# A change to a kernel

A Trainium2 kernel in Tile for eight cores. Each change is traced through the code before it is run; then its result is given, and at the end why.

## The inputs

From the reference program:

~~~python
D_MODEL = 1024
BATCH = 1
SEQ = 2048
DEPTH = 1
HEAD_DIM = 64
A_Q_HEADS = 8
A_KV_HEADS = 2
A_WINDOW = 128
B_GROUPS = ((128, 1), (512, 4), (2048, 16))
B_HEADS_PER_GROUP = 8
A_WIDTH = A_Q_HEADS * HEAD_DIM
B_WIDTH = B_HEADS_PER_GROUP * HEAD_DIM
N_BRANCHES = 2
N_BUCKETS = 32
MAX_DISTANCE = 1024
REL_HEADS = A_Q_HEADS + len(B_GROUPS) * B_HEADS_PER_GROUP
PROJ_SIZES = (A_WIDTH, A_KV_HEADS * HEAD_DIM, A_KV_HEADS * HEAD_DIM,
              len(B_GROUPS) * B_WIDTH, len(B_GROUPS) * B_WIDTH, len(B_GROUPS) * B_WIDTH,
              A_WIDTH, B_WIDTH, N_BRANCHES * D_MODEL)
IN_WIDTH = sum(PROJ_SIZES)
EPS = 1e-6
NEG_INF = -1e30
kernel_name = "hybrid_gated_window_dilated_attention_block"
_drawn_inputs = setup_float32
def setup_float32(seed: int = 0) -> dict:
    key = jax.random.key(0)
    ks = jax.random.split(key, 16)
    f32 = jnp.float32
    x = jax.random.normal(ks[0], (BATCH, SEQ, D_MODEL), f32)
    norm_gain = 1.0 + 0.02 * jax.random.normal(ks[1], (DEPTH, D_MODEL), f32)
    w_in = jax.random.normal(ks[2], (DEPTH, D_MODEL, IN_WIDTH), f32) * D_MODEL ** -0.5
    q_norm_a = 1.0 + 0.02 * jax.random.normal(ks[3], (DEPTH, HEAD_DIM), f32)
    k_norm_a = 1.0 + 0.02 * jax.random.normal(ks[4], (DEPTH, HEAD_DIM), f32)
    q_norm_b = 1.0 + 0.02 * jax.random.normal(ks[5], (DEPTH, HEAD_DIM), f32)
    k_norm_b = 1.0 + 0.02 * jax.random.normal(ks[6], (DEPTH, HEAD_DIM), f32)
    sink_a = 0.5 * jax.random.normal(ks[7], (DEPTH, A_Q_HEADS), f32)
    rel_bias = 0.5 * jax.random.normal(ks[8], (N_BUCKETS, REL_HEADS), f32)
    w_branch_a = jax.random.normal(ks[9], (DEPTH, A_WIDTH, D_MODEL), f32) * A_WIDTH ** -0.5
    w_branch_b = jax.random.normal(ks[10], (DEPTH, B_WIDTH, D_MODEL), f32) * B_WIDTH ** -0.5
    b_merge = 0.1 * jax.random.normal(ks[11], (DEPTH, N_BRANCHES, D_MODEL), f32)
    w_out = jax.random.normal(ks[12], (DEPTH, D_MODEL, D_MODEL), f32) * D_MODEL ** -0.5
    return {"x": x, "norm_gain": norm_gain, "w_in": w_in, "q_norm_a": q_norm_a,
            "k_norm_a": k_norm_a, "q_norm_b": q_norm_b, "k_norm_b": k_norm_b,
            "sink_a": sink_a, "rel_bias": rel_bias, "w_branch_a": w_branch_a,
            "w_branch_b": w_branch_b, "b_merge": b_merge, "w_out": w_out}
def setup_float32(seed=0):
    import zlib
    import numpy as np
    out = dict(_drawn_inputs(seed))
    spreads = {}
    factors = {'norm_gain': 8.0,
     'q_norm_a': 8.0,
     'k_norm_a': 8.0,
     'q_norm_b': 8.0,
     'k_norm_b': 8.0,
     'sink_a': 8.0,
     'rel_bias': 3.027,
     'b_merge': 8.0}
    for name, (base, spread) in spreads.items():
        noise = np.random.default_rng([zlib.crc32(name.encode()), seed]).standard_normal(out[name].shape)
        drawn = base * np.exp(spread * noise) if base else spread * noise
        out[name] = jnp.asarray(drawn.astype(out[name].dtype))
    for name, factor in factors.items():
        out[name] = (out[name] * factor).astype(out[name].dtype)
    return out
def setup_inputs():
    return {k: jnp.asarray(v).astype(jnp.bfloat16) for k, v in setup_float32(0).items()}
~~~

## The kernel

This version passes the check below.

~~~python
import math
import ml_dtypes
import numpy as np
import concourse.bass as bass
from concourse import mybir
from concourse.dve_ops import TENSOR_TENSOR_REDUCE, TENSOR_TENSOR_REDUCE_ADD_MIN
from concourse.libnrt import PhysicalAddress, get_dma_mask_from_physical
from concourse.masks import make_identity
from concourse.replica_groups import logical_to_physical_core_id
F32 = mybir.dt.float32
BF = mybir.dt.bfloat16
FH = mybir.dt.float16
AF = mybir.ActivationFunctionType
OP = mybir.AluOpType
AX = mybir.AxisListType
PSUM = bass.MemoryType.PSUM
DRAM = bass.MemoryType.DRAM
S = 2048
D = 1024
NT = 16
KD = 8
EPS = 1e-6
NEG = -1e30
ALL = [list(range(8))]
DIL = (1, 1, 4, 16)
HALF = (128, 64, 64, 64)
def input_shard_spec():
    return {"sink_a": (None, ("core_a", "core_b", "hbm"))}
def _bucket(rel):
    half = 16
    me = 8
    n = np.abs(rel)
    nf = np.maximum(n, me).astype(np.float32)
    large = me + (
        np.log(nf / np.float32(me)).astype(np.float32)
        / np.float32(math.log(1024 / me))
        * np.float32(half - me)
    ).astype(np.int32)
    large = np.minimum(large, half - 1)
    return (rel > 0).astype(np.int32) * half + np.where(n < me, n, large)
def _onehots():
    oh = np.zeros((33, 4, 512), np.float32)
    j = np.arange(512)
    rel = j - 255
    for g in range(4):
        ok = np.abs(rel) <= HALF[g]
        b = _bucket(rel * DIL[g])
        oh[b[ok], g, j[ok]] = 1.0
        oh[32, g, j[~ok]] = 1.0
    return oh.astype(ml_dtypes.bfloat16)
def kernel(tc, ins, outs):
    nc = tc.nc
    x = ins["x"]
    out = outs[0]
    w_in = ins["w_in"]
    pid = nc.partition_id()
    PE = nc.tensor
    oh_dram = nc.inline_tensor(_onehots(), name="bucket_onehot")
    from contextlib import ExitStack
    with ExitStack() as st:
        cst = st.enter_context(tc.tile_pool(name="cst", bufs=1))
        dram = st.enter_context(tc.tile_pool(name="dram", bufs=1, space=DRAM))
        wk = st.enter_context(tc.tile_pool(name="wk", bufs=2))
        pp = st.enter_context(tc.tile_pool(name="pp", bufs=2, space=PSUM))
        xn = cst.tile([128, 2, D], BF, name="xn", tag="wmg")
        po = nc.sync.snap(pid + 0)
        pa = nc.scalar.snap(pid + 0)
        for j, h, c in ((0, 0, 0), (0, 1, 3), (1, 0, 1), (1, 1, 2)):
            eng, o = (nc.scalar, pa) if h else (nc.sync, po)
            eng.dma_start(
                xn[64 * h : 64 * h + 64, j, :],
                x[0, c * 512 : (c + 1) * 512, :].rearrange("(s i) d -> i s d", i=64)[:, bass.ds(o, 1), :].rearrange(
                    "i s d -> i (s d)"))
        rows = cst.tile([32, 128], BF, name="rows")
        nc.vector.memset(rows[:], 0.0)
        nc.sync.dma_start(rows[0:8, :], ins["norm_gain"][0, :].rearrange("(k p) -> k p", p=128))
        wraw = cst.tile([128, KD, 768], BF, name="wraw", tag="w16a")
        hd = pid * 64
        def load_w(eng, slot, base, o, n):
            o = eng.snap(o)
            for g in range(n):
                eng.dma_start(
                    wraw[:, :, (slot + g) * 64 : (slot + g + 1) * 64],
                    w_in[0, :, base + 512 * g : base + 512 * g + 512][:, bass.ds(o, 64)].rearrange(
                        "(k p) c -> p k c", p=128),
                )
        load_w(nc.scalar, 0, 2304, hd, 3)
        load_w(nc.scalar, 3, 0, hd, 1)
        rbh = cst.tile([33, 4], BF, name="rbh")
        nc.vector.memset(rbh[:], NEG)
        nc.sync.dma_start(
            rbh[0:32, :], ins["rel_bias"][:, :].rearrange("b (g h) -> b g h", h=8)[:, :, bass.ds(po, 1)].rearrange(
                "b g h -> b (g h)"))
        oh = cst.tile([33, 4, 512], BF, name="oh", tag="yT")
        nc.sync.dma_start(oh[:], oh_dram[:, :, :])
        hTo = cst.tile([128, 4, 64, KD], FH, name="hTo", tag="hTo")
        hT = cst.tile([128, 4, 8, 64 * KD], FH, name="hT", tag="big")
        kvall = cst.tile([128, 2, 8, 256], FH, name="kvall", tag="yR")
        xst = ExitStack()
        cc = xst.enter_context(tc.collective(replica_groups=ALL, shared_outs=[hT[:], kvall[:]], sems=5))
        order = ExitStack()
        order.enter_context(tc.manual_schedule(engines={mybir.EngineType.Pool}))
        idf = cst.tile([128, 128], F32, name="idf")
        make_identity(nc, idf[:])
        idb = cst.tile([128, 128], BF, name="idb")
        nc.vector.tensor_copy(idb[:], idf[:])
        idh = cst.tile([128, 128], FH, name="idh")
        eye = nc.vector.tensor_copy(idh[:], idf[:])
        mhalf = cst.tile([128, 8], F32, name="mhalf")
        nc.gpsimd.memset(mhalf[:], -0.5)
        zer = cst.tile([128, 512], BF, name="zer")
        nc.vector.memset(zer[:], 0.0)
        qz = [cst.tile([128, S], FH, name=f"qz{g}") for g in range(4)]
        for g in range(4):
            lo = 64 if g in (0, 2) else 0
            (nc.vector if g < 2 else nc.gpsimd).memset(qz[g][lo : lo + 64, :], 0.0)
        warm = cst.tile([128, 1], F32, name="warm")
        nc.scalar.activation(warm[:], idf[:, 0:1], AF.Tanh)
        def warm_up(n):
            for i in range(n):
                wps = pp.tile([128, 512], F32, name="wps", tag="acc", bufs=1)
                PE.matmul(wps[:], idb[:], zer[:], start=True, stop=True)
        warm_up(6)
        gain = cst.tile([128, KD], F32, name="gain")
        so = cst.tile([128, 2], F32, name="so")
        ro = cst.tile([128, 2], F32, name="ro")
        xop = []
        def put_rows(c):
            j, h = ((0, 0), (1, 0), (1, 1), (0, 1))[c]
            return nc.vector.tensor_tensor(
                hTo[:, c, :, :].rearrange("p i k -> p k i"), xop[j][:, :, 64 * h : 64 * h + 64],
                gain[:].unsqueeze(2).to_broadcast([128, KD, 64]), op=OP.mult)
        for j in range(2):
            junk = wk.tile([128, D], BF, name="junk", tag="ptS")
            with tc.issue_after(eye.ins):
                nc.vector.custom_op(
                    TENSOR_TENSOR_REDUCE, out=junk[:], in0=xn[:, j, :], in1=xn[:, j, :],
                    s0=EPS, s1=1.0 / D, accum_out=so[:, j : j + 1])
            nc.gpsimd.tensor_tensor(ro[:, j : j + 1], so[:, j : j + 1], mhalf[:, 0:1], op=OP.pow)
            xh = wk.tile([128, D], FH, name="xh", tag="ptS")
            nc.vector.tensor_scalar_mul(xh[:], xn[:, j, :], ro[:, j : j + 1])
            ps = pp.tile([128, KD, 128], FH, name="xop", tag="tr")
            if j == 0:
                gps = pp.tile([128, 32], BF, name="gps", tag="acc", bufs=1)
                PE.transpose(gps[:], rows[:], idb[0:32, 0:32])
                nc.vector.tensor_copy(gain[:], gps[:, 0:8])
            for k in range(KD):
                lastp = PE.transpose(ps[:, k, :], xh[:, k * 128 : (k + 1) * 128], idh[:])
            xop.append(ps)
            if j == 0:
                put_rows(0)
        for c in range(1, 4):
            last = put_rows(c)
        def send_rows(c):
            inc = cc.remote_dma_broadcast_einops(
                hT[:, c], hTo[:, c].rearrange("p i k -> p (i k)"), remote_sem=cc.sems[c], repeat="R p f -> S p R f")
            cc.wait_inc(cc.sems[c], inc, acquire=[hT[:, c]])
        send_rows(0)
        kvw = cst.tile([128, KD, 256], BF, name="kvw")
        load_w(nc.gpsimd, 4, 768, hd, 3)
        nc.gpsimd.dma_start(kvw[:], w_in[0, :, 512:768].rearrange("(k p) c -> p k c", p=128))
        load_w(nc.gpsimd, 7, 3840, hd, 3)
        load_w(nc.gpsimd, 10, 5376, hd, 2)
        kvr = cst.tile([128, NT, 130], FH, name="kvr")
        kvs = cst.tile([128, 2, 2, 2, 64], FH, name="kvs")
        nc.gpsimd.memset(kvr[:, :, 128:129].bitcast(BF), 1.0)
        def own_kv():
            kvp = pp.tile([128, 2, 256], F32, name="kvp", tag="acc", bufs=1)
            for m in range(2):
                for k in range(KD):
                    lh = hTo[:, 2 * m : 2 * m + 2].rearrange("p c i k -> p (c i) k")[:, :, k]
                    PE.matmul(kvp[:, m, :], lh, kvw[:, k, :], start=(m == 0 and k == 0), stop=(k == KD - 1),
                              skip_group_check=True)
            sq = wk.tile([128, 512], F32, name="sq")
            sq3 = sq[:, 0:256].rearrange("p (m c) -> p m c", m=2)
            nc.scalar.activation(sq3, kvp[:, :, 0:128], AF.Square)
            s4 = wk.tile([128, 8], F32, name="s8")
            nc.vector.tensor_reduce(s4[:, 0:4], sq[:, 0:256].rearrange("p (h c) -> p h c", c=64), axis=AX.X, op=OP.add)
            nc.gpsimd.tensor_scalar(s4[:, 0:4], s4[:, 0:4], 1.0 / 64, EPS, op0=OP.mult, op1=OP.add)
            r4 = wk.tile([128, 8], F32, name="r8")
            nc.gpsimd.tensor_tensor(r4[:, 0:4], s4[:, 0:4], mhalf[:, 0:4], op=OP.pow)
            nc.scalar.activation(
                kvs[:, :, :, 1, :].bitcast(BF), kvp[:, :, 128:256].rearrange("p m (h c) -> p m h c", c=64), AF.Copy)
            nc.vector.tensor_tensor(
                kvs[:, :, :, 0, :], kvp[:, :, 0:128].rearrange("p m (h c) -> p m h c", c=64),
                r4[:, 0:4].rearrange("p (m h) -> p m h", m=2).unsqueeze(3).to_broadcast([128, 2, 2, 64]), op=OP.mult)
        def send_kv():
            inc = cc.remote_dma_broadcast_einops(
                kvall[:], kvs[:].rearrange("p m h x c -> p m (h x c)"), remote_sem=cc.sems[4], repeat="R p m f -> S p m R f")
            cc.wait_inc(cc.sems[4], inc, acquire=[kvall[:]])
        def take_kv():
            o = nc.s_assert_within(nc.gpsimd.snap(pid >> 2), 0, 1)
            for l in range(2):
                for u in range(2):
                    src = kvall[64 * l : 64 * l + 64].rearrange(
                        "p m (r u) (h f) -> p u (m r) h f", u=2, h=2)[:, u, :, bass.ds(o, 1), :]
                    nc.gpsimd.dma_start(
                        kvr[64 * u : 64 * u + 64, 8 * l : 8 * l + 8, 0:128], src.rearrange("p t h f -> p t (h f)"))
        def kvpos(t):
            return t // 4 % 2 * 8 + t // 8 * 4 + t % 4
        late = ExitStack()
        late.enter_context(tc.issue_after(last.ins))
        late.enter_context(tc.issue_after(lastp.ins))
        hTv = hT[:].rearrange("p c r (i k) -> p (c r i) k", k=KD)
        rows2 = cst.tile([32, 128], BF, name="rows2")
        nc.vector.memset(rows2[:], 0.0)
        nc.sync.dma_start(rows2[8:24, :], ins["b_merge"][0].rearrange("g d -> (g d)").rearrange("(k p) -> k p", p=128))
        for col, nm in enumerate(("q_norm_a", "q_norm_b", "k_norm_a", "k_norm_b")):
            nc.sync.dma_start(
                rows2[24 + col : 25 + col, :].rearrange("p (h c) -> p h c", h=2),
                ins[nm][0:1, :].unsqueeze(1).to_broadcast([1, 2, 64]))
        sink_b = cst.tile([128, 1], BF, name="sink_b")
        nc.vector.memset(sink_b[:], 0.0)
        nc.sync.dma_start(sink_b[:], ins["sink_a"][0:1, 0:1].to_broadcast([128, 1]))
        cols = cst.tile([128, 32], F32, name="cols")
        bm = cst.tile([128, 16], F32, name="bm")
        hg = cst.tile([128, 2], F32, name="hg")
        sink = cst.tile([128, 1], F32, name="sink")
        def columns():
            bps = pp.tile([128, 32], BF, name="bps", tag="acc", bufs=1)
            PE.transpose(bps[:], rows2[:], idb[0:32, 0:32])
            nc.vector.tensor_copy(cols[:], bps[:])
            nc.vector.tensor_scalar_mul(bm[:], cols[:, 8:24], 0.5)
            nc.vector.scalar_tensor_tensor(hg[:], cols[:, 24:26], 0.125, cols[:, 26:28], op0=OP.mult, op1=OP.mult)
        kT = cst.tile([128, 2, S], FH, name="kT", tag="kT")
        vs1 = cst.tile([128, 17, 66], BF, name="vs1")
        vs4 = cst.tile([128, 4, 5, 66], BF, name="vs4")
        vs16 = cst.tile([128, 16, 66], BF, name="vs16")
        nc.gpsimd.memset(vs1[:, :, 64:65], 1.0)
        nc.gpsimd.memset(vs4[:, :, :, 64:65], 1.0)
        nc.gpsimd.memset(vs16[:, :, 64:65], 1.0)
        nc.gpsimd.memset(vs1[64:128, 0, 0:65], 0.0)
        nc.gpsimd.memset(vs1[0:64, 16, 0:65], 0.0)
        nc.gpsimd.memset(vs4[64:128, :, 0, 0:65], 0.0)
        nc.gpsimd.memset(vs4[0:64, :, 4, 0:65], 0.0)
        vd = dram.tile([2, S, 64], BF, name="vd")
        sgT = cst.tile([128, 2, 8, 128], BF, name="sgT")
        ndt = cst.tile([128, 3, NT, 66], F32, name="ndt", tag="nd")
        comb = cst.tile([128, 3, NT, 66], F32, name="comb")
        nd = [ndt[:, g] for g in range(3)] + [comb[:, 2]]
        ndd = dram.tile([2, S, 66], F32, name="ndd")
        bias = [None] * 4
        def make_bias(g):
            bsk = dram.tile([128 * 512 + 512], BF, name=f"bsk{g}")
            lrep = wk.tile([128, 512], BF, name="lrep", tag="sb", bufs=4)
            nc.vector.tensor_copy(lrep[:], pls[g][:])
            nc.sync.dma_start(bsk[0 : 128 * 512].rearrange("(p j) -> p j", p=128), lrep[:])
            n = 384 if g == 0 else 256
            bt = cst.tile([128, n], BF, name=f"bias{g}")
            c0 = 255 - (128 if g == 0 else 64)
            src = bsk[c0 : c0 + 128 * 511].rearrange("(p j) -> p j", j=511)[:, 0:n]
            nc.sync.dma_start(bt[:], src)
            bias[g] = bt
        qns = {}
        sgs = {}
        def proj_phases(t):
            pq = pp.tile([128, 512], F32, name="pq", tag="pq")
            for k in range(KD):
                lh = hTv[:, t * 128 : (t + 1) * 128, k]
                mm = PE.matmul(pq[:, 0:448], lh, wraw[:, k, 0:448], start=(k == 0), stop=(k == KD - 1))
            sq = wk.tile([128, 512], F32, name="sq")
            nc.scalar.activation(sq[:, 0:448], pq[:, 0:448], AF.Square)
            s8 = wk.tile([128, 8], F32, name="s8")
            nc.vector.tensor_reduce(s8[:, 0:7], sq[:, 0:448].rearrange("p (h c) -> p h c", c=64), axis=AX.X, op=OP.add)
            nc.gpsimd.tensor_scalar(s8[:, 0:7], s8[:, 0:7], 1.0 / 64, EPS, op0=OP.mult, op1=OP.add)
            r8 = wk.tile([128, 8], F32, name="r8")
            nc.gpsimd.tensor_tensor(r8[:, 0:7], s8[:, 0:7], mhalf[:, 0:7], op=OP.pow)
            yield mm
            pv = pp.tile([128, 320], F32, name="pv", **(dict(tag="sc") if t in (1, 3, 5, 7) else dict(tag="pv", bufs=1)))
            for k in range(KD):
                lh = hTv[:, t * 128 : (t + 1) * 128, k]
                PE.matmul(pv[:], lh, wraw[:, k, 448:768], start=(k == 0), stop=(k == KD - 1))
            vz = wk.tile([128, 5, 64], BF, name="vz", bufs=4)
            nc.scalar.activation(vz[:], pv[:].rearrange("p (h c) -> p h c", c=64), AF.Copy)
            th = wk.tile([128, 2, 64], F32, name="th")
            nc.scalar.activation(th[:], pv[:, 192:320].rearrange("p (h c) -> p h c", c=64), AF.Tanh, scale=0.5)
            qn = wk.tile([128, 512], FH, name="qn", bufs=4)
            nc.vector.tensor_tensor(
                qn[:, 64:512].rearrange("p (h c) -> p h c", c=64), pq[:, 0:448].rearrange("p (h c) -> p h c", c=64),
                r8[:, 0:7].unsqueeze(2).to_broadcast([128, 7, 64]), op=OP.mult)
            if t >= 3:
                nc.gpsimd.tensor_copy(qn[:, 0:64], kvr[:, kvpos(t), 0:64])
            qns[t] = qn
            sg = wk.tile([128, 2, 64], BF, name="sg", bufs=4)
            nc.vector.scalar_tensor_tensor(sg[:], th[:], 1.0, vz[:, 3:5, :], op0=OP.add, op1=OP.mult)
            sgs[t] = sg
            nc.gpsimd.tensor_copy(vs1[(64 if t else 0) : (128 if t else 64), t, 0:64], vz[0:64, 0, :])
            e = 64 if t == NT - 1 else 0
            nc.gpsimd.tensor_copy(vs1[e : e + 64, t + 1, 0:64], vz[64:128, 0, :])
            nc.sync.dma_start(
                vd[:, t * 128 : (t + 1) * 128, :].rearrange("g p d -> p g d"), vz[:, 1:3, :])
            if t % 4 == 1:
                c = t // 4
                if c == 0:
                    nc.sync.dma_start(vs4[0:64, :, 0, 0:64], vd[0, 0:256, :].rearrange("(p r) d -> p r d", r=4))
                else:
                    s4 = 512 * c - 256
                    nc.sync.dma_start(
                        vs4[:, :, c, 0:64], vd[0, s4 : s4 + 512, :].rearrange("(p r) d -> p r d", r=4))
            if t == NT - 1:
                nc.sync.dma_start(vs4[64:128, :, 4, 0:64], vd[0, S - 256 : S, :].rearrange("(p r) d -> p r d", r=4))
                nc.sync.dma_start(vs16[:, :, 0:64], vd[1, :, :].rearrange("(p r) d -> p r d", r=16))
            yield
        def qk_pair(i):
            cs = slice(i * 256, (i + 1) * 256)
            for t in (2 * i, 2 * i + 1):
                if t < 3:
                    nc.gpsimd.tensor_copy(qns[t][:, 0:64], kvr[:, kvpos(t), 0:64])
            ps = pp.tile([128, 4, 256], FH, name="qkp", tag="tr")
            for b in range(4):
                for j in range(2):
                    PE.transpose(ps[:, b, j * 128 : (j + 1) * 128], qns[2 * i + j][:, b * 128 : (b + 1) * 128], idh[:])
            nc.vector.tensor_copy(kT[:, :, cs], ps[:, 0:2, :])
            nc.scalar.activation(qz[0][0:64, cs], ps[0:64, 2, :], AF.Copy, scale=hg[0:64, 0:1])
            nc.vector.tensor_scalar_mul(qz[1][64:128, cs], ps[64:128, 2, :], hg[64:128, 1:2])
            nc.scalar.activation(qz[2][0:64, cs], ps[0:64, 3, :], AF.Copy, scale=hg[0:64, 1:2])
            nc.vector.tensor_scalar_mul(qz[3][64:128, cs], ps[64:128, 3, :], hg[64:128, 1:2])
            pst = pp.tile([128, 256], BF, name="sgp", tag="tr")
            for j in range(2):
                PE.transpose(pst[:, j * 128 : (j + 1) * 128], sgs[2 * i + j][:].rearrange("p h c -> p (h c)"), idb[:])
            nc.vector.tensor_scalar_mul(
                sgT[:, :, i], pst[:].rearrange("p (n j) -> p j n", j=2), 0.5)
        def a_tile(t):
            k0 = max(0, t - 1)
            k1 = min(NT, t + 2)
            blocks = [((kb - k0) * 128, kvr[:, kvpos(kb), 64:129].bitcast(BF)) for kb in range(k0, k1)]
            return (0, t, qz[0][:, t * 128 : (t + 1) * 128], kT[:, 0, k0 * 128 : k1 * 128],
                    (k1 - k0) * 128, (k0 - t + 1) * 128, blocks)
        def win_tile(g, col, q_ap, k_fn, ln, j, vblk):
            lo = max(0, 128 * j - 64)
            hi = min(ln, 128 * j + 192)
            blocks = [(0, vblk(j)), (hi - lo - 128, vblk(j + 1))]
            return (g, col, q_ap, k_fn(lo, hi), hi - lo, lo - (128 * j - 64), blocks)
        def g1_tile(t):
            return win_tile(1, t, qz[1][:, t * 128 : (t + 1) * 128], lambda lo, hi: kT[:, 0, lo:hi], S, t,
                            lambda b: vs1[:, b, 0:65])
        def g4_tile(m):
            j, r = divmod(m, 4)
            k4 = kT[:, 1, :].rearrange("p (n r) -> p r n", r=4)
            q4 = qz[2][:].rearrange("p (n r) -> p r n", r=4)
            return win_tile(2, m, q4[:, r, 128 * j : 128 * (j + 1)], lambda lo, hi: k4[:, r, lo:hi], 512, j,
                            lambda b: vs4[:, r, b, 0:65])
        def g16_tile(r):
            k16 = kT[:, 1, :].rearrange("p (n r) -> p r n", r=16)
            q16 = qz[3][:].rearrange("p (n r) -> p r n", r=16)
            return (3, r, q16[:, r, :], k16[:, r, :], 128, 64, [(0, vs16[:, r, 0:65])])
        def attend(tiles):
            for phase in attend_phases(tiles):
                pass
        def attend_phases(tiles):
            n = len(tiles)
            bank = None
            probs = []
            scores = []
            for g, col, q_ap, k_ap, nk, b0, blocks in tiles:
                if bank is None or used + nk > 512:
                    bank = pp.tile([128, 512], F32, name="sps", tag="sc")
                    used = 0
                PE.matmul(bank[:, used : used + nk], q_ap, k_ap, start=True, stop=True)
                scores.append(bank[:, used : used + nk])
                used += nk
            for (g, col, q_ap, k_ap, nk, b0, blocks), ps in zip(tiles, scores):
                sb = wk.tile([128, 384], F32, name="sb", bufs=4)
                nm = nd[g][:, col, 65:66]
                nc.vector.custom_op(
                    TENSOR_TENSOR_REDUCE_ADD_MIN,
                    out=sb[:, 0:nk], in0=ps, in1=bias[g][:, b0 : b0 + nk],
                    s0=3.0e38, s1=-1.0, accum_out=nm)
                p = wk.tile([128, 384], FH, name="pr", bufs=4)
                nc.scalar.activation(p[:, 0:nk], sb[:, 0:nk], AF.Exp, bias=nm, scale=-1.0)
                probs.append(p)
            yield
            pt = pp.tile([128, 8, 128], FH, name="ptp", tag="tr")
            nb = 0
            for (g, col, q_ap, k_ap, nk, b0, blocks), p in zip(tiles, probs):
                for o, v_ap in blocks:
                    PE.transpose(pt[:, nb, :], p[:, o : o + 128], idh[:])
                    nb += 1
            ptS = wk.tile([128, 8, 128], FH, name="ptS", bufs=2)
            nc.vector.tensor_copy(ptS[:, 0:nb, :], pt[:, 0:nb, :])
            yield
            acc = pp.tile([128, 4, 65], F32, name="acc", tag="acc", bufs=1)
            nb = 0
            for i, (g, col, q_ap, k_ap, nk, b0, blocks) in enumerate(tiles):
                for bi, (o, v_ap) in enumerate(blocks):
                    PE.matmul(acc[:, i, :], ptS[:, nb, :], v_ap,
                              start=(bi == 0), stop=(bi == len(blocks) - 1))
                    nb += 1
            gs = [t[0] for t in tiles]
            if all(g == gs[0] for g in gs):
                c0 = tiles[0][1]
                dc = tiles[1][1] - c0
                nc.scalar.copy(nd[gs[0]][:, c0 : c0 + dc * (n - 1) + 1 : dc, 0:65], acc[:, 0:n, :])
            else:
                for i, t in enumerate(tiles):
                    nc.scalar.copy(nd[t[0]][:, t[1], 0:65], acc[:, i, :])
            yield
        def store_nd(g, c):
            if g == 1:
                d = ndd[0, c * 512 : (c + 1) * 512, :].rearrange("(t p) d -> p t d", p=128)
            else:
                d = ndd[1, c * 512 : (c + 1) * 512, :].rearrange("(p r) d -> p r d", r=4)
            nc.sync.dma_start(d, nd[g][:, 4 * c : 4 * c + 4, :])
        def load_nd(g, c):
            nc.sync.dma_start(
                comb[32 * c : 32 * c + 32, g - 1],
                ndd[g - 1, c * 512 : (c + 1) * 512, :].rearrange("(p r) d -> p r d", r=16))
        wmg = cst.tile([128, 2, KD, D], BF, name="wmg", tag="wmg")
        def after_x(dst):
            nc.gpsimd.tensor_copy(dst, hT[:, 3, 7, 511:512])
        def load_wmg(b):
            for i in range(2):
                after_x(wmg[:, b, 0, i * 512 : i * 512 + 1])
                nc.sync.dma_start(
                    wmg[:, b, :, i * 512 : (i + 1) * 512],
                    w_in[0, :, 6400 + b * D + i * 512 : 6400 + b * D + i * 512 + 512].rearrange(
                        "(k p) c -> p k c", p=128))
        xo = cst.tile([128, 2, D], BF, name="xo")
        hTg = cst.tile([128, 256 * KD], FH, name="hTg", tag="hTo")
        hTov = hTg[:].rearrange("p (n j k) -> p j n k", n=128, j=2)
        def load_xo():
            after_x(xo[:, 0, 0:1])
            after_x(xo[:, 1, 0:1])
            o = nc.sync.snap(pid * 256)
            xs = x[0, bass.ds(o, 256), :].rearrange("(n j) d -> j n d", j=2)
            for j in range(2):
                nc.sync.dma_start(xo[:, j, :], xs[j])
            o = nc.sync.snap(pid * 2048)
            nc.sync.dma_start(
                hTg[:], hT[:].rearrange("p c r f -> p (c r f)")[:, bass.ds(o, 2048)])
        gT = cst.tile([128, 16, 256], FH, name="gT")
        def gate_block(i):
            ps = pp.tile([128, 256], F32, name="mgp", tag="pq")
            for k in range(KD):
                PE.matmul(ps[:].rearrange("p (j n) -> p j n", j=2), wmg[:, i // 8, k, (i % 8) * 128 : (i % 8 + 1) * 128], hTov[:, :, :, k],
                          start=(k == 0), stop=(k == KD - 1))
            nc.scalar.activation(gT[:, i, :], ps[:], AF.Tanh, bias=bm[:, i : i + 1], scale=0.5)
        yT = cst.tile([128, 2, 8, 128], BF, name="yT", tag="yT")
        def finish_a(c):
            for phase in finish_a_phases(c):
                pass
        def finish_a_phases(c):
            t4 = slice(4 * c, 4 * c + 4)
            esk = wk.tile([128, 4], F32, name="esk")
            nc.scalar.activation(esk[:], nd[0][:, t4, 65], AF.Exp, bias=sink[:], scale=1.0)
            nc.gpsimd.tensor_tensor(esk[:], esk[:], nd[0][:, t4, 64], op=OP.add)
            yield
            ca = wk.tile([128, 4], F32, name="ca")
            nc.vector.reciprocal(ca[:], esk[:])
            oa = wk.tile([128, 4, 64], BF, name="oa")
            nc.gpsimd.tensor_tensor(
                oa[:], nd[0][:, t4, 0:64], ca[:].unsqueeze(2).to_broadcast([128, 4, 64]), op=OP.mult)
            tag = dict(tag="sc") if c < 2 else dict(tag="pv", bufs=1) if c == 2 else dict(tag="pq")
            yp = pp.tile([128, 2, 128], F32, name="ypa", **tag)
            for i in range(2):
                PE.matmul(yp[:, i, :], oa[:, 2 * i : 2 * i + 2, :].rearrange("p t c -> p (t c)"), idb[:],
                          start=(i == 0), stop=True, skip_group_check=True)
            yield
            for u in range(2):
                us = slice(64 * u, 64 * u + 64)
                nc.vector.tensor_tensor(
                    yT[0:64, :, 2 * c : 2 * c + 2, us],
                    yp[us].rearrange("p s (n j) -> p j s n", j=2),
                    sgT[0:64, :, 2 * c : 2 * c + 2, us], op=OP.mult)
        proj = [proj_phases(t) for t in range(NT)]
        with tc.manual_schedule(
                engines={mybir.EngineType.DVE, mybir.EngineType.Activation, mybir.EngineType.PE}):
            lhs = cst.tile([33, 4, 128], BF, name="rbrep")
            nc.vector.tensor_copy(lhs[:], rbh[:].unsqueeze(2).to_broadcast([33, 4, 128]))
            pls = []
            for g in range(4):
                pls.append(pp.tile([128, 512], F32, name="pl", tag="sc" if g < 2 else "pq"))
                PE.matmul(pls[g][:], lhs[:, g, :], oh[:, g, :], start=True, stop=True)
            for g in (2, 3, 0, 1):
                make_bias(g)
            warm_up(3)
            send_rows(1)
            next(proj[0])
            own_kv()
            next(proj[1])
            send_kv()
            next(proj[0])
            next(proj[1])
            next(proj[2])
            columns()
            next(proj[2])
            take_kv()
        late.close()
        for s in range(3, NT):
            tiles = []
            i = s - 4
            if 0 <= i < NT:
                tiles += [a_tile(i), g1_tile(i)]
            m = s - 8
            if 0 <= m < NT:
                tiles.append(g4_tile(m))
            att = attend_phases(tiles) if tiles else iter(())
            next(att, None)
            if s < NT:
                next(proj[s])
            if s == 3:
                qk_pair(0)
            if s % 2 == 0 and s >= 4:
                qk_pair(s // 2 - 1)
            next(att, None)
            if s < NT:
                next(proj[s])
            next(att, None)
            if s in (3, 5):
                send_rows((s + 1) // 2)
            if s == 5:
                xst.close()
            if s == 5:
                nc.gpsimd.tensor_copy(sink[:], sink_b[:])
                load_wmg(0)
            if s == 6:
                load_xo()
            if s == 8:
                load_wmg(1)
            if s in (9, 13):
                load_nd(1, s // 4 - 2)
            if s in (13,):
                load_nd(2, s // 4 - 3)
            if 0 <= i < NT and i % 4 == 3:
                store_nd(1, i // 4)
            if 0 <= m < NT and m % 4 == 3:
                store_nd(2, m // 4)
            if s in (8, 12):
                finish_a(s // 4 - 2)
        wlate = cst.tile([128, 2 * 4 * D + KD * D], BF, name="wlate", tag="big")
        wbr = wlate[:, 0 : 8 * D].rearrange("p (b h d) -> p b h d", b=2, h=4)
        wo = wlate[:, 8 * D :].rearrange("p (k d) -> p k d", k=KD)
        def load_wbr(b, after):
            v = ins["w_branch_b" if b else "w_branch_a"][0].rearrange("(u s p) d -> u p s d", u=2, p=64)
            nc.gpsimd.tensor_copy(wbr[:, b, 0, 0:1], after)
            nc.sync.dma_start(wbr[0:64, b], v[b])
            nc.sync.dma_start(wbr[64:128, b], v[1 - b])
        qk_pair(7)
        load_wbr(0, vs16[:, 15, 63:64])
        attend([g4_tile(m) for m in range(8, 12)])
        store_nd(2, 2)
        finish_a(2)
        load_nd(1, 2)
        load_nd(2, 1)
        attend([g1_tile(i) for i in range(12, 16)])
        store_nd(1, 3)
        attend([g4_tile(m) for m in range(12, 16)])
        store_nd(2, 3)
        load_nd(2, 2)
        load_nd(1, 3)
        load_nd(2, 3)
        load_wbr(1, comb[:, 1, 15, 63:64])
        nc.gpsimd.tensor_copy(wo[:, 0, 0:1], comb[:, 1, 15, 63:64])
        nc.sync.dma_start(wo, ins["w_out"][0].rearrange("(k p) c -> p k c", p=128))
        yR = cst.tile([128, 2, 2, 8, 128], BF, name="yR", tag="yR")
        yRA, yRB = yR[:, 0], yR[:, 1]
        yst = ExitStack()
        cy = yst.enter_context(
            tc.collective(replica_groups=ALL, shared_outs=[yR[:]], sems=4, stream="y"))
        def exchange(b, j):
            hs = slice(64 * b, 64 * b + 64)
            dst = (yRB if b else yRA)[hs, j]
            inc = cy.remote_dma_broadcast_einops(
                dst, yT[hs, j], remote_sem=cy.sems[2 * b + j], rearrange="R p S f -> S p R f")
            cy.wait_inc(cy.sems[2 * b + j], inc, acquire=[dst])
        def merge_phases(j):
            o = slice(j, 16, 2)
            oBC = cst.tile([128, 3, 8, 64], BF, name=f"oBC{j}", tag=f"qz{j + 1}")
            mx, den = comb[:, :, o, 65], comb[:, :, o, 64]
            mm = wk.tile([128, 8], F32, name="mm")
            nc.vector.tensor_tensor(mm[:], mx[:, 0], mx[:, 1], op=OP.min)
            nc.vector.tensor_tensor(mm[:], mm[:], mx[:, 2], op=OP.min)
            f2 = wk.tile([128, 3, 8], F32, name="f2")
            nc.vector.tensor_tensor(f2[:], mm[:].unsqueeze(1).to_broadcast([128, 3, 8]), mx, op=OP.subtract)
            nc.scalar.activation(f2[:], f2[:], AF.Exp)
            yield
            dd = wk.tile([128, 3, 8], F32, name="dd")
            nc.vector.tensor_tensor(dd[:], f2[:], den, op=OP.mult)
            ds = wk.tile([128, 8], F32, name="ds")
            nc.vector.tensor_tensor(ds[:], dd[:, 0], dd[:, 1], op=OP.add)
            nc.vector.tensor_tensor(ds[:], ds[:], dd[:, 2], op=OP.add)
            nc.vector.reciprocal(ds[:], ds[:])
            nc.vector.tensor_tensor(f2[:], f2[:], ds[:].unsqueeze(1).to_broadcast([128, 3, 8]), op=OP.mult)
            yps = []
            for h in range(2):
                oh4 = slice(8 * h + j, 8 * h + j + 7, 2)
                h4 = slice(4 * h, 4 * h + 4)
                behind = nc.gpsimd.tensor_tensor(
                    oBC[:, 2, h4, :], comb[:, 2, oh4, 0:64],
                    f2[:, 2, h4].unsqueeze(2).to_broadcast([128, 4, 64]), op=OP.mult)
                nc.vector.tensor_tensor(
                    oBC[:, 0:2, h4, :], comb[:, 0:2, oh4, 0:64],
                    f2[:, 0:2, h4].unsqueeze(3).to_broadcast([128, 2, 4, 64]), op=OP.mult)
            yield
            yp = pp.tile([128, 4, 128], F32, name="ypb", tag="pv", bufs=1)
            for r in range(4):
                for b in range(3):
                    PE.matmul(yp[:, r, :], oBC[:, b, 2 * r : 2 * r + 2, :].rearrange("p r c -> p (r c)"), idb[:],
                              start=(r == 0 and b == 0), stop=(b == 2), skip_group_check=True)
            for u in range(2):
                last = nc.vector.tensor_tensor(
                    yT[64:128, j].rearrange("p s (q r) -> p (s q) r", r=8)[:, :, u::2],
                    yp[64 * u : 64 * u + 64].rearrange("p r q -> p q r"),
                    sgT[64:128, j].rearrange("p s (u r) -> p (s u) r", r=8)[:, :, u::2], op=OP.mult)
            exchange(1, j)
            yield behind, last
        e0, e1 = [attend_phases([g16_tile(8 * h + 2 * r) for r in range(4)]) for h in range(2)]
        o0, o1 = [attend_phases([g16_tile(8 * h + 2 * r + 1) for r in range(4)]) for h in range(2)]
        a0, a1 = [attend_phases([a_tile(i), a_tile(i + 1)]) for i in (12, 14)]
        for i in range(6):
            gate_block(i)
        gate = (gate_block(i) for i in range(6, 16))
        m0, m1, fa = merge_phases(0), merge_phases(1), finish_a_phases(3)
        with tc.manual_schedule(engines={mybir.EngineType.DVE, mybir.EngineType.Activation}):
            def run(*steps):
                for step in steps:
                    next(step, None)
            run(e0, e1, e0, gate, a0, e1, e0, gate, a1, e1, gate, a0, m0, a1, a0, gate, m0, a1, fa, o0,
                fa, o1, m0, gate, o0, fa)
            for j in range(2):
                exchange(0, j)
            run(gate, o1, o0, gate, o1, m1, gate)
            for j in range(2):
                nc.scalar.copy(yRA[64:128, j, 0:4, :], yRA[0:64, j, 4:8, :])
            run(gate, m1, gate, gate)
            behind, last = next(m1)
        order.close()
        tc.hold_ready_signals(ALL, behind.ins, stream="out")
        yst.close()
        taA = cst.tile([128, KD, 256], F32, name="taA", tag="nd")
        for i in range(0, KD, 2):
            pa = pp.tile([128, 2, 256], F32, name="pa", tag="tr")
            for u in range(2):
                for h in range(4):
                    PE.matmul(pa[:, u, :].rearrange("p (j n) -> p j n", j=2), wbr[:, 0, h, (i + u) * 128 : (i + u + 1) * 128], yRA[:, :, h, :],
                              start=(h == 0), stop=(h == 3))
            with tc.issue_after(last.ins):
                nc.vector.scalar_tensor_tensor(taA[:, i : i + 2], gT[:, i : i + 2, :], 1.0, pa[:], op0=OP.add, op1=OP.mult)
        mT = cst.tile([128, KD, 256], BF, name="mT", tag="kT")
        ob = cst.tile([128, 2, D], BF, name="ob", tag="qz3")
        full = cst.tile([128, 4, 7, 512], BF, name="full", tag="wmg")
        Pool, SP = mybir.EngineType.Pool, mybir.EngineType.SP
        with tc.collective(replica_groups=ALL, shared_outs=[full[:]], sems=4, stream="out") as cc:
            cc.wait_entry_barrier(synchronizes=[full[:]])
            for j in range(2):
                js = slice(j * 128, (j + 1) * 128)
                nc.vector.tensor_copy(yRB[0:64, j, 0:4, :], yRB[64:128, j, 4:8, :])
                for q in range(2):
                    pb = pp.tile([128, 4, 128], F32, name="pb", tag="tr")
                    for u in range(4):
                        i = 4 * q + u
                        for h in range(4):
                            PE.matmul(pb[:, u, :], wbr[:, 1, h, i * 128 : (i + 1) * 128], yRB[:, j, h, :],
                                      start=(u == 0 and h == 0), stop=(h == 3), skip_group_check=True)
                    tb = wk.tile([128, 4, 128], F32, name="tb", tag="sq")
                    nc.vector.scalar_tensor_tensor(
                        tb[:], gT[:, 8 + 4 * q : 12 + 4 * q, js], 1.0, pb[:], op0=OP.add, op1=OP.mult)
                    nc.vector.tensor_tensor(mT[:, 4 * q : 4 * q + 4, js], tb[:], taA[:, 4 * q : 4 * q + 4, js], op=OP.add)
                for hf in range(2):
                    cs = slice(hf * 512, (hf + 1) * 512)
                    ps = pp.tile([128, 512], F32, name="op", tag="sc")
                    for k in range(KD):
                        PE.matmul(ps[:], mT[:, k, js], wo[:, k, cs], start=(k == 0), stop=(k == KD - 1))
                    nc.vector.scalar_tensor_tensor(ob[:, j, cs], ps[:], 0.5, xo[:, j, cs], op0=OP.mult, op1=OP.add)
                    n = 2 * j + hf
                    for arm in tc.SwitchCoreId([Pool, SP], n=128):
                        r = arm.logical % 8
                        first = arm.logical - r
                        phys = [logical_to_physical_core_id(first + q, arm.node_id_4) for q in range(8)]
                        masks = [get_dma_mask_from_physical(p, phys[0]) for p in phys]
                        if r:
                            to = PhysicalAddress.from_phys(phys[0])
                            cc.remote_dma(full[:, n, r - 1, :], ob[:, j, cs], remote_sem=cc.sems[n],
                                          pid=to.pnc, routing_id=to.rid, dma_engine_mask=masks[r])
                        else:
                            inc = sum(bin(m).count("1") for m in masks[1:])
                            cc.wait_inc(cc.sems[n], inc, acquire=[full[:, n]])
                            ov = out[0, :, cs].rearrange("(s n j) d -> j n s d", s=8, j=2)[j]
                            nc.sync.dma_start(ov[:, 0, :], ob[:, j, cs])
                            nc.sync.dma_start(ov[:, 1:4, :], full[:, n, 0:3])
                            nc.sync.dma_start(ov[:, 4:8, :], full[:, n, 3:7])
~~~

## The check

Each version is built for the chip and then run in the instruction-level simulator with its race detector on. The run must end, and the outputs must be finite and agree with the reference within bounds. A version can fail by a data race, a semaphore race, a deadlock, NaN or inf, wrong values, a read of memory that it has not written, or a refusal by the build. The simulator fills memory that was never written with NaN and refuses most reads of bytes that still belong to an earlier tile. Tile gives a tile its slot at its first write; tiles of one tag take their slots in the order in which the code first writes them, while other ready work may be reordered; a deadlock over slots is found when the kernel is built.

## Change 1, to the kernel above

~~~diff
--- before.py
+++ after.py
@@ -173,12 +173,11 @@
                               skip_group_check=True)
             sq = wk.tile([128, 512], F32, name="sq")
             sq3 = sq[:, 0:256].rearrange("p (m c) -> p m c", m=2)
-            nc.scalar.activation(sq3, kvp[:, :, 0:128], AF.Square)
+            nc.scalar.activation(sq3, kvp[:, :, 0:128], AF.Square, scale=0.125)
             s4 = wk.tile([128, 8], F32, name="s8")
             nc.vector.tensor_reduce(s4[:, 0:4], sq[:, 0:256].rearrange("p (h c) -> p h c", c=64), axis=AX.X, op=OP.add)
-            nc.gpsimd.tensor_scalar(s4[:, 0:4], s4[:, 0:4], 1.0 / 64, EPS, op0=OP.mult, op1=OP.add)
             r4 = wk.tile([128, 8], F32, name="r8")
-            nc.gpsimd.tensor_tensor(r4[:, 0:4], s4[:, 0:4], mhalf[:, 0:4], op=OP.pow)
+            nc.gpsimd.tensor_scalar(r4[:, 0:4], s4[:, 0:4], EPS, -0.5, op0=OP.add, op1=OP.pow)
             nc.scalar.activation(
                 kvs[:, :, :, 1, :].bitcast(BF), kvp[:, :, 128:256].rearrange("p m (h c) -> p m h c", c=64), AF.Copy)
             nc.vector.tensor_tensor(
@@ -259,12 +258,11 @@
                 lh = hTv[:, t * 128 : (t + 1) * 128, k]
                 mm = PE.matmul(pq[:, 0:448], lh, wraw[:, k, 0:448], start=(k == 0), stop=(k == KD - 1))
             sq = wk.tile([128, 512], F32, name="sq")
-            nc.scalar.activation(sq[:, 0:448], pq[:, 0:448], AF.Square)
+            nc.scalar.activation(sq[:, 0:448], pq[:, 0:448], AF.Square, scale=0.125)
             s8 = wk.tile([128, 8], F32, name="s8")
             nc.vector.tensor_reduce(s8[:, 0:7], sq[:, 0:448].rearrange("p (h c) -> p h c", c=64), axis=AX.X, op=OP.add)
-            nc.gpsimd.tensor_scalar(s8[:, 0:7], s8[:, 0:7], 1.0 / 64, EPS, op0=OP.mult, op1=OP.add)
             r8 = wk.tile([128, 8], F32, name="r8")
-            nc.gpsimd.tensor_tensor(r8[:, 0:7], s8[:, 0:7], mhalf[:, 0:7], op=OP.pow)
+            nc.gpsimd.tensor_scalar(r8[:, 0:7], s8[:, 0:7], EPS, -0.5, op0=OP.add, op1=OP.pow)
             yield mm
             pv = pp.tile([128, 320], F32, name="pv", **(dict(tag="sc") if t in (1, 3, 5, 7) else dict(tag="pv", bufs=1)))
             for k in range(KD):
@@ -506,14 +504,14 @@
             if s < NT:
                 next(proj[s])
             next(att, None)
-            if s in (3, 5):
-                send_rows((s + 1) // 2)
+            if s in (3, 4):
+                send_rows(s - 1)
             if s == 5:
                 xst.close()
-            if s == 5:
+            if s == 7:
                 nc.gpsimd.tensor_copy(sink[:], sink_b[:])
                 load_wmg(0)
-            if s == 6:
+            if s == 7:
                 load_xo()
             if s == 8:
                 load_wmg(1)
~~~

### Trace

1. The hunks, in order.
 - Hunk 1, `own_kv`: `Square` of `kvp[:, :, 0:128]` gains `scale=0.125`; the two Pool steps (mult/add in place on `s4`, then `pow` with `mhalf`) become one `tensor_scalar` from `s4` to `r4`, add then pow. Tags `sq`, `s8`, `r8`; PSUM tag `acc`.
 - Hunk 2, `proj_phases`: the same on `pq[:, 0:448]`, `s8[:, 0:7]`, `r8[:, 0:7]`; PSUM tag `pq`.
 - Hunk 3, main loop: `send_rows(2)` stays at s=3, `send_rows(3)` moves from s=5 to s=4; the `sink` copy and `load_wmg(0)` move from s=5 to s=7; `load_xo()` moves from s=6 to s=7. Buffers `hT`, `hTo`, `cc.sems[3]`, `sink`, `wmg`, `xo`, `hTg`.

2. Hunk 1, arithmetic. The old result is (sum(x²)·(1/64) + EPS)^-0.5. The Trainium skill's ScalarE page gives ACTIVATE as func(scale·in + bias), so the new square is (x/8)² = x²/64. The reduction over c=64 then yields the mean square, and `EPS, -0.5, op0=OP.add, op1=OP.pow` gives (mean + EPS)^-0.5. The factor 1/8 is a power of two, so scaling is exact in fp32 for ordinary values. The two forms agree. The base is at least 1e-6, so the power yields neither NaN nor infinity.

3. Hunk 1, shapes and writers. `sq[:, 0:256]` is written whole by the activation, since `sq3` is 2×128 columns. `tensor_reduce` folds it to `s4[:, 0:4]`. The Pool instruction reads those four columns and writes `r4[:, 0:4]`. The multiply into `kvs` reads `r4[:, 0:4]` as (m h), 2×2. Every byte read has a writer. The in-place Pool write of `s4` is gone and nothing else read its result.

4. Hunk 1, legality. Is a Pool `tensor_scalar` with `pow` as second operation allowed? Both operands are SBUF fp32 tiles, so the rule that GpSimd cannot touch PSUM is kept. The kernel already issues `nc.gpsimd.tensor_scalar` with two immediates and two operations, and `nc.gpsimd.tensor_tensor(..., op=OP.pow)` on fp32 with -0.5. The new line joins these two capabilities. The Trainium skill does not list the operations of a Pool `tensor_scalar`, so a small residue of doubt stays. No printed line refuses it. The ACTIVATE with an immediate scale on a PSUM source already stands in `AF.Tanh, scale=0.5`.

5. Hunk 2, trips t=0, 8, 15. Each writes `sq[:, 0:448]`, reduces 7 groups of 64, and writes `r8[:, 0:7]`, which the `qn` multiply broadcasts to 7×64. Does removing a Pool instruction drop an order? The Pool read of `s8` depends on the DVE reduction, and the DVE read of `r8` depends on the Pool write; Tile derives both from the tile accesses. Tags `s8` and `r8` still have two slots each; the first writers in sequence are DVE for `s8` and Pool for `r8`, in code order as before. `own_kv` sits between `next(proj[0])` and `next(proj[1])`, sharing the tags: first writes run proj0, own_kv, proj1. At proj1 the slot of proj0's `r8` is still held. Its reader is proj0's `qn` multiply, which comes in the second `next(proj[0])`, after proj1's first phase in code order. That needs checking.

6. The count of `r8` slots: proj0 and own_kv take the two; proj0's is held until the DVE multiply of its second phase, while own_kv's last reader is the DVE multiply into `kvs`, before proj1's reduction in DVE's manual order, so proj1 takes own_kv's slot. Pool's manual order is proj1's `r8`, then the `send_kv` work. DVE's manual order has proj1's reduction, then proj0's multiply. That multiply needs `pq` and `r8` of proj0 only, so DVE reaches it, since DVE's instruction between is the reduction into `s8`. For `s8`: proj1 wants proj0's slot, last read by proj0's `tensor_scalar`, long before. Previously the `pow` was that last reader, equally early. PE and ACT of proj0's second phase wait on nothing from proj1's `r8`. There is no cycle. `mhalf` is still used by `ro`, so its write remains consumed.

7. Hunk 3, the sends. The old expression gave c=2 at s=3 and (5+1)//2=3 at s=5. The new `s - 1` gives 2 at s=3 and 3 at s=4. Each c goes out once, so `cc.sems[3]` gets one broadcast's increment and one `wait_inc`. `hTo[:, 3]` is written by `put_rows(3)` before the loop, so the earlier send has its data. `hT[:, 3]` is read from tile t=12 on (512 rows are four tiles), far later.

8. Can the earlier wait hang? The wait for `cc.sems[3]` now stands on Pool in trip 4, before trip 5's norm and V copies. Its increments come from all the cores' sends at the same place in their Pool order, and each core sends before it waits. Reaching that place needs trip 4's Pool work: the norm for t=4, the copy into `qns[2]` in `qk_pair(1)`, the copy from `kvr` into `qn` for t=4, and V copies, all fed by trips up to 4, by `hT[:, 1]`, awaited in `send_rows(1)`, and by `kvall`, awaited in `send_kv`. None needs a later Pool instruction. `xst.close()` at s=5 still follows all five sends and waits, so the collective stays open for one trip with nothing outstanding in it.

9. Is `sink` in time? Its new writer is in trip 7. The first reader is `finish_a(0)` at s=8, in `bias=sink[:]`. Pool's order puts the write before that trip's work, and Tile sees write then read. `sink_b` is untouched.

10. `load_wmg(0)` at s=7. Tag `wmg` passes from `xn` to `wmg` to `full`. The first write is now `after_x(wmg[:, 0, 0, 0:1])` in trip 7; `xn` was last read before the loop. `load_wmg(1)` at s=8 follows. The first `gate_block` is after the loop. `after_x` reads `hT[:, 3, 7, 511:512]`, acquired at s=4.

11. `load_xo` at s=7. `hTg` takes the slot of `hTo`, whose last readers are `own_kv` and the DMA of `send_rows(3)`, earlier than before. The DMA reads 2048 columns of `hT` under a dynamic offset after every chunk's acquire and after the close. `wlate`, the next owner of tag `big`, is first written after the loop. `xo` is read only at the end. All tags keep their order.

12. Weighing. No ordering or slot fault appears: the riskiest moved access is the `sink` read at s=8, closed by its copy at s=7, and the earlier wait on `cc.sems[3]`, closed by send-before-wait on every core. What remains open is whether the builder takes `pow` in a Pool `tensor_scalar`; the existing Pool `pow` makes that likely. The forecast is a pass.

Verdict before the run: it passes the check (chance of passing: 84 in 100).

### Result

The version was refused by the build.

~~~text
AssertionError: tensor_scalar on nc.gpsimd: op0=add and op1=pow must each be one of bypass, add, subtract, mult, max, min, is_equal, is_gt, is_ge, is_le, is_lt, the Pool engine's TENSOR_SCALAR op set (neuron-cc: NCC_IXCG966 "Instruction engine check failed (Pool)"; a bit-vector op pair is a Vector-engine-only form there, NCC_IBIR766). not_equal and the bit-vector ops run on nc.vector.tensor_scalar; divide, pow, mod and abs_max on neither engine's tensor_scalar
~~~

## Trying a fix

The message refuses a `tensor_scalar` on `nc.gpsimd` with op0=add and op1=pow: `pow` is outside the Pool engine's TENSOR_SCALAR op set. Steps 4 and 12 left this open and took it for likely legal, because Pool already runs `pow`. That existing `pow` is a `tensor_tensor` against `mhalf`, a different instruction, so it proves nothing about this one. Hunk 1 set the fault off in `own_kv` and hunk 2 wrote it again in `proj_phases`, on `r8`. The message names no line, but both carry the refused pair and both need mending. One repair is to add EPS with allowed ops and take the power by `tensor_tensor`. The vector engine's `tensor_scalar` is no way out, since the message bars `pow` from it too. The 1/64 stays in `scale=0.125`, so the first step multiplies by 1.0.

~~~diff
--- before.py
+++ after.py
@@ -178,5 +178,6 @@
             nc.vector.tensor_reduce(s4[:, 0:4], sq[:, 0:256].rearrange("p (h c) -> p h c", c=64), axis=AX.X, op=OP.add)
             r4 = wk.tile([128, 8], F32, name="r8")
-            nc.gpsimd.tensor_scalar(r4[:, 0:4], s4[:, 0:4], EPS, -0.5, op0=OP.add, op1=OP.pow)
+            nc.gpsimd.tensor_scalar(s4[:, 0:4], s4[:, 0:4], 1.0, EPS, op0=OP.mult, op1=OP.add)
+            nc.gpsimd.tensor_tensor(r4[:, 0:4], s4[:, 0:4], mhalf[:, 0:4], op=OP.pow)
             nc.scalar.activation(
                 kvs[:, :, :, 1, :].bitcast(BF), kvp[:, :, 128:256].rearrange("p m (h c) -> p m h c", c=64), AF.Copy)
@@ -263,5 +264,6 @@
             nc.vector.tensor_reduce(s8[:, 0:7], sq[:, 0:448].rearrange("p (h c) -> p h c", c=64), axis=AX.X, op=OP.add)
             r8 = wk.tile([128, 8], F32, name="r8")
-            nc.gpsimd.tensor_scalar(r8[:, 0:7], s8[:, 0:7], EPS, -0.5, op0=OP.add, op1=OP.pow)
+            nc.gpsimd.tensor_scalar(s8[:, 0:7], s8[:, 0:7], 1.0, EPS, op0=OP.mult, op1=OP.add)
+            nc.gpsimd.tensor_tensor(r8[:, 0:7], s8[:, 0:7], mhalf[:, 0:7], op=OP.pow)
             yield mm
             pv = pp.tile([128, 320], F32, name="pv", **(dict(tag="sc") if t in (1, 3, 5, 7) else dict(tag="pv", bufs=1)))
~~~

Both Pool forms return to those the passing kernel uses, mult/add then a `tensor_tensor` power, so the refused pair is gone. The value is (mean + EPS)^-0.5, with 1/64 applied once. Tags, slots and first writers match the kernel before the change. The remaining risk is hunk 3, which the refusal hid: `send_rows(3)` one trip earlier and the loads later. Its sources are written before the loop and every tag keeps its order, so a pass is likely. Chance of passing: 89 in 100.

The patched version passed the check.

The build now accepts both places and the check passes, so the patch cures the fault for the check; the patched version was not run on a chip. The `scale=0.125` and the moves in the main loop stay. Given up is the fusion: `own_kv` and `proj_phases` again use two Pool instructions each, the first multiplying by 1.0.

## Why change 1 failed

The rule comes from the message: each operation of a Pool `tensor_scalar` must be in that instruction's own set. The assertion is on the operations, so shapes and values play no part. Before the change the first Pool step used only mult and add, and the power stood in a `tensor_tensor`, outside the reach of this rule. The message does not say which place was met first; `next(proj[0])` runs before `own_kv()`, so it was likely hunk 2's line in `proj_phases`, and not hunk 1's in `own_kv`, as the section on the fix has it.

On a chip. The build refuses this version, so no program exists and nothing reaches a chip.

The trace in hindsight. Step 4 went wrong. It asked the right question, then joined two separate facts: `nc.gpsimd.tensor_scalar` with mult and add, and `nc.gpsimd.tensor_tensor(..., op=OP.pow)`. It assumed that an operation legal in one instruction form is legal in another on the same engine. The printed code gave a warning: the passing kernel keeps a whole tile, `mhalf`, filled with -0.5, only to feed `pow` as a tensor operand, in three places. An immediate would be the shorter form, so the tile hints that the immediate form is refused. Step 12 repeated the assumption as "likely".

Step 2's arithmetic with `scale=0.125` stands in the patched version, which agrees with the reference within bounds. Step 6's no-cycle finding is consistent with it too, since tags and order of first writes are the same. The moves in the main loop, steps 7 to 11, also stand there, so their conclusion held, but two of their grounds did not. Step 7 says that `hT[:, 3]` is read from t=12 on; `after_x` and the `hTg` load of `load_xo` read it in trip 7, as steps 10 and 11 themselves show. Step 8 places the wait for `cc.sems[3]` on Pool, and step 12 builds on that; by default `cc.wait_inc` executes nothing and holds no engine, and this core's later accesses to `hT[:, 3]` wait for the count. For the same reason step 8 has no ground for saying that nothing is outstanding once the sends and waits are issued: the rows of the last send may still be arriving.

To carry over. When a change writes a Pool `tensor_scalar` with a new operation, by fusing two instructions or otherwise, check each operation against that instruction's own set: `pow` accepted in a Pool `tensor_tensor` does not make it legal in `tensor_scalar`, and a constant tile kept just to feed it is a warning.
